# A change to a kernel

A Trainium2 kernel in Tile. Each change is traced through the code before it is run; then its result is given, and at the end why.

## The inputs

From the reference program:

~~~python
D_MODEL = 2048
BATCH = 1
SEQ = 128
DEPTH = 1
DEC_BATCH = 1
DEC_SEQ = 256
PAST_LEN = 128
GRID_W = 64
CHUNK = 128
EPS = 1e-6
M_HEADS = 4
M_DK = 256
M_DV = 256
M_WIDTH = M_HEADS * M_DV
R_HEADS = 8
R_DK = 128
R_DV = 128
R_WIDTH = R_HEADS * R_DV
ROPE_BASE = 10000.0
ROPE_FREQS = R_DK // 4
S_HEADS = 16
S_P = 64
S_GROUPS = 2
S_N = 128
S_WIDTH = S_HEADS * S_P
CONV_W = 4
CONV_CH = S_WIDTH + 2 * S_GROUPS * S_N
D_FF = 4 * D_MODEL
N_BRANCH = 3
IN_SIZES = (M_HEADS * M_DK, M_HEADS * M_DK, M_WIDTH, M_WIDTH, 2 * M_HEADS, 2 * M_HEADS,
            R_HEADS * R_DK, R_HEADS * R_DK, R_WIDTH, R_WIDTH,
            S_WIDTH, CONV_CH, 2 * S_HEADS,
            N_BRANCH * D_MODEL)
IN_COLS = sum(IN_SIZES)
kernel_name = "hybrid_mlstm_retnet_ssd_diffusion_step"
_first_inputs = setup_inputs
_narrow_inputs = setup_inputs
~~~

The reference program's inputs, by name, type and shape:

~~~text
x_prompt: float32 [1, 128, 2048]
x_sample: float32 [1, 256, 2048]
c: float32 [1, 2048]
state_mlstm_C: float32 [1, 1, 2, 4, 256, 256]
state_mlstm_n: float32 [1, 1, 2, 4, 256]
state_mlstm_m: float32 [1, 1, 2, 4]
state_ret: float32 [1, 1, 2, 8, 128, 128]
state_ssd: float32 [1, 1, 2, 16, 64, 128]
c_ctx: float32 [2048]
w_mod: float32 [1, 2048, 12288]
b_mod: float32 [1, 12288]
norm_mix_g: float32 [1, 2048]
norm_mlp_g: float32 [1, 2048]
w_in: float32 [1, 2048, 16944]
m_igate_b: float32 [1, 2, 4]
m_fgate_b: float32 [1, 2, 4]
m_norm_g: float32 [1, 1024]
r_decay: float32 [1, 2, 8]
r_norm_g: float32 [1, 1024]
s_conv_w: float32 [1, 4, 1536]
s_conv_b: float32 [1, 1536]
s_dt_bias: float32 [1, 2, 16]
s_a_log: float32 [1, 2, 16]
s_d: float32 [1, 16]
s_norm_g: float32 [1, 1024]
w_br_m: float32 [1, 1024, 2048]
w_br_r: float32 [1, 1024, 2048]
w_br_s: float32 [1, 1024, 2048]
w_out: float32 [1, 2048, 2048]
w_ff1: float32 [1, 2048, 8192]
w_ff2: float32 [1, 8192, 2048]
final_norm_g: float32 [2048]
~~~

## The kernel

This version passes the check below. Parts that the changes do not touch are left out, as marked.

~~~python
from collections import deque
from contextlib import ExitStack
import concourse.bass as bass
import concourse.tile as tile
from concourse import mybir
from concourse._compat import with_exitstack
F32 = mybir.dt.float32
F32R = mybir.dt.float32r
AF = mybir.ActivationFunctionType
ALU = mybir.AluOpType
PSUM = bass.MemoryType.PSUM
DRAM = bass.MemoryType.DRAM
D = 2048
T = 384
KT = D // 128
DFF = 8192
EPS = 1e-6
MQ, MK, MV, MO, MI = 0, 1024, 2048, 3072, 4096
RQ, RK, RV, RG = 4112, 5136, 6160, 7184
SZ, SX, SDT, GL = 8208, 9232, 10768, 10800
GRP = ((0, 0, 128), (1, 128, 384))
CW = {}
CWID = 0
for _n, _s in (("ident", 128), ("wkp", 2), ("sel2", 2), ("mm", 1), ("dm", 1), ("dmm", 1), ("sgn", 1), ("eps", 2),
               ("triU", 128), ("triL", 128), ("bigF", 128), ("bigB", 128), ("ones", 128),
               ("relF", 128), ("relB", 128), ("pqF", 128), ("pqB", 128),
               ("cosq", 128), ("sinq", 128), ("cosk", 128), ("sink", 128)):
    CW[_n] = (CWID, _s)
    CWID += _s
CW0, CW1 = CW["triU"][0], CW["relF"][0]
class Block:
    def __init__(self, kind, operand, evac, kt, post=None, pre=None, sync=False):
        self.kind, self.operand, self.evac, self.kt = kind, operand, evac, kt
        self.post, self.pre, self.sync, self.ps, self.pops = post, pre, sync, None, 0
        self.work, self.hold = [], 0
@with_exitstack
def hybrid_step(ctx: ExitStack, tc: tile.TileContext, cpack, x_prompt, x_sample, c, state_mlstm_C,
                state_mlstm_n, state_mlstm_m, state_ret, state_ssd, c_ctx, w_mod, b_mod, norm_mix_g,
                norm_mlp_g, w_in, m_igate_b, m_fgate_b, m_norm_g, r_decay, r_norm_g, s_conv_w, s_conv_b,
                s_dt_bias, s_a_log, s_d, s_norm_g, w_br_m, w_br_r, w_br_s, w_out, w_ff1, w_ff2,
                final_norm_g, y_prompt, y_sample, new_C, new_n, new_m, new_ret, new_ssd):
    nc = tc.nc
    act, dve, pool, pe, sp = nc.scalar, nc.vector, nc.gpsimd, nc.tensor, nc.sync
    RAWB, SPB = 6, 3
    class Pool:
        def __init__(self, name, side="left", space=None):
            self.st = ExitStack()
            kw = {"space": space} if space is not None else {"side": side, "reuse_waits": "tile"}
            self.p = self.st.enter_context(tc.tile_pool(name=name, bufs=1, **kw))
        def __call__(self, shape, name, bufs=1, tag=None, dt=F32):
            return self.p.tile(shape, dt, name=name, tag=tag or name, bufs=bufs)
        def close(self):
            self.st.close()
    psum = Pool("psum", space=PSUM)
    dram = Pool("dram", space=DRAM)
    cst = Pool("cst")
    strm = Pool("strm")
    hp = Pool("hp")
    P = {}
    def bank(name="sb"):
        return psum([128, 512], name, bufs=4, tag="s")
    def gbank(name="gb"):
        return psum([128, 512], name, bufs=4, tag="g")
    def raw_tile():
        return strm([128, 1024], "raw", bufs=RAWB)
    def r3(ap, a):
        return ap.rearrange("p (a b) -> p a b", a=a)
    def rnd(out, in_, **kw):
        act.activation(out=out, in_=in_, func=AF.Copy, **kw)
    def tt(eng, out, a, b, op):
        eng.tensor_tensor(out=out, in0=a, in1=b, op=op)
    def bcast(ap, axis, n):
        u = ap.unsqueeze(axis)
        s = list(u.shape)
        s[axis] = n
        return u.to_broadcast(s)
    def mm(out, l, r, start=True, stop=True):
        pe.matmul(out, l, r, start=start, stop=stop)
    def tp(out, in_):
        n = in_.shape[0]
        pe.transpose(out, in_, ident[0:n, 0:n])
    raw_list, unit_list = [], []
    raws, splits, done = {}, {}, set()
    pos = {"raw": 0, "split": 0, "used": 0}
    pend_evac, bg, delayed = [], deque(), []
    tune = {"bg": 1, "rate": 0.0, "due": 0.0, "pops": 3, "mx": 0}
    mods = deque()
    def strip(w, c0, kt, operand, evac, kind="A", row0=0, post=None, pre=None, sync=False, hold=0):
        uk, ncol = (2, 512) if kind == "B5" else (4, 256)
        blk = Block(kind, operand, evac, kt, post, pre, sync)
        blk.pops, blk.hold = tune["pops"], hold
        for k0 in range(0, kt, uk):
            a = row0 + k0 * 128
            raw_list.append((w[a:a + uk * 128, c0:c0 + ncol].rearrange("(k p) f -> p k f", p=128), uk))
            unit_list.append((blk, len(raw_list) - 1, k0, uk))
            tune["due"] += tune["rate"]
            if mods and tune["due"] >= 1:
                m = mods.popleft() + (tune["mx"],)
                tune["due"] -= 3 if m[2] == 7 else 1
                raw_list.append((mod_src(*m[:3]), 2))
                unit_list.append((Block("M", m, None, KT), len(raw_list) - 1, 0, 1))
    def raw_done(i):
        done.add(i)
        while pos["used"] in done:
            done.discard(pos["used"])
            pos["used"] += 1
    def emit_raws():
        while pos["raw"] < min(len(raw_list), pos["used"] + RAWB):
            src, nk = raw_list[pos["raw"]]
            t = raw_tile()
            sp.dma_start(out=r3(t, nk), in_=src)
            raws[pos["raw"]] = t
            pos["raw"] += 1
    def emit_splits(n):
        while pos["split"] < min(n, len(unit_list)):
            i = pos["split"]
            blk, ri, k0, uk = unit_list[i]
            emit_raws()
            while ri not in raws:
                pop_mods(1)
                emit_raws()
            if blk.kind != "M":
                s = raws.pop(ri)
                hi = strm([128, 1024], "whi", bufs=SPB, dt=F32R)
                lo = strm([128, 1024], "wlo", bufs=SPB, dt=F32R)
                rnd(hi, s)
                tt(dve, lo, s, hi.bitcast(F32), ALU.subtract)
                splits[i] = (r3(hi, uk), r3(lo, uk))
                raw_done(ri)
            pos["split"] += 1
    def flush_evac():
        for b in pend_evac:
            b.evac(b.ps)
            b.ps = None
            if b.post:
                b.post()
        pend_evac.clear()
    def later(n, fn):
        delayed.append([n, fn])
    def run_delayed(everything=False):
        cur = delayed[:]
        delayed.clear()
        for e in cur:
            e[0] -= 1
            if e[0] <= 0 or everything:
                e[1]()
            else:
                delayed.append(e)
    def bg_steps(n):
        while n and bg:
            try:
                next(bg[0])
                n -= 1
            except StopIteration:
                bg.popleft()
    def drain():
        while bg:
            bg_steps(1)
    def products(blk):
        n = blk.kt - 1
        if blk.kind == "A":
            for k, wh, wl in blk.work:
                ah, al = blk.operand(k)
                for cc in range(2):
                    o, q = blk.ps[cc][:, 0:T], slice(128 * cc, 128 * cc + 128)
                    mm(o, wh[:, q], ah, k == 0, False)
                    mm(o, wh[:, q], al, False, False)
                    mm(o, wl[:, q], ah, False, k == n)
        elif blk.kind == "B2":
            for k, wh, wl in blk.work:
                ah, al = blk.operand(k)
                for t in range(3):
                    o, q = blk.ps[t // 2][:, 256 * (t % 2):256 * (t % 2) + 256], slice(128 * t, 128 * t + 128)
                    mm(o, ah[:, q], wh, k == 0 and t == 2, False)
                    mm(o, ah[:, q], wl, False, False)
                    mm(o, al[:, q], wh, False, k == n and t > 0)
        else:
            for t in range(3):
                o, q = blk.ps[t], slice(128 * t, 128 * t + 128)
                for k, wh, wl in blk.work:
                    ah, al = blk.operand(k)
                    mm(o, ah[:, q], wh, k == 0, False)
                    mm(o, ah[:, q], wl, False, False)
                    mm(o, al[:, q], wh, False, k == n)
    def run_units():
        for i, (blk, ri, k0, uk) in enumerate(unit_list):
            if k0 == 0 and blk.sync:
                flush_evac()
            emit_splits(i + SPB)
            emit_raws()
            run_delayed()
            if k0 == 0 and blk.pre:
                blk.pre()
            if blk.kind == "M":
                mod_tile(*blk.operand, raws.pop(ri), ri)
                continue
            wh, wl = splits.pop(i)
            end = k0 + uk == blk.kt
            if k0 == 0:
                blk.ps = [gbank(), gbank()] + ([bank()] if blk.kind == "B5" else [])
                if blk.kind == "B2":
                    mm(blk.ps[0], zcol, zero, True, False)
            blk.work.extend((k0 + kk, wh[:, kk], wl[:, kk]) for kk in range(uk))
            if end or not blk.hold or k0 + blk.hold * uk < blk.kt:
                products(blk)
                blk.work = []
            bg_steps(tune["bg"])
            pop_mods(blk.pops)
            flush_evac()
            if end:
                pend_evac.append(blk)
        flush_evac()
    cp = cst([128, CW1], "cp")
    def K(n):
        o, s = CW[n]
        return cp[:, o:o + s] if o < CW1 else P["cr"][:, o - CW1:o - CW1 + s]
    ident, ones = K("ident"), K("ones")
    start = Pool("start", "right")
    xt = start([128, 3, D], "xt")
    xsrc = [x_prompt[0], x_sample[0, 0:128], x_sample[0, 128:256]]
    crow = start([32, 128], "crow")
    vr1 = start([64, 128], "vr1")
    def rows(v):
        return v.rearrange("(a b) -> a b", b=128)
    sp.dma_start(out=crow[0:16], in_=rows(c_ctx))
    sp.dma_start(out=crow[16:32], in_=rows(c[0]))
    sp.dma_start(out=cp[:, 0:CW0], in_=cpack[:, 0:CW0])
    for i in range(3):
        sp.dma_start(out=xt[:, i], in_=xsrc[i])
    for o, v in ((0, norm_mix_g[0]), (16, norm_mlp_g[0]), (32, b_mod[0, 0:D]), (48, b_mod[0, D:2 * D])):
        sp.dma_start(out=vr1[o:o + 16], in_=rows(v))
    biasv = cst([128, 1], "biasv")
    alog = cst([64, 1], "alog")
    m0 = cst([64, 1], "m0")
# ... lines 235 to 239 left out
    def colv(v):
        return v.rearrange("(a b) -> a b", b=1)
    later_loads = deque()
    def load_later(dst, src):
        later_loads.append(lambda: sp.dma_start(out=dst, in_=src))
    cs = cst([128, KT, 32], "cs")
    pool.memset(cs, 0.0)
    zero = cs[0:1].bitcast(mybir.dt.bfloat16)[:, :, 32:64]
    zcol = cs[0:1].bitcast(mybir.dt.bfloat16).rearrange("p k (m e) -> p (k m) e", e=8)[:, :, 4]
    pt = bank()
    tp(pt[:, 0:32], crow)
    for v in range(2):
        act.activation(out=cs[:, :, v], in_=pt[:, 16 * v:16 * v + 16], func=AF.Silu)
    pt = bank()
    tp(pt[:, 0:64], vr1)
    vec = cst([128, 164], "vec")
    dve.tensor_copy(out=vec[:, 0:64], in_=pt[:, 0:64])
# ... lines 257 to 262 left out
    def take_vectors(vr2, vr3):
        p = bank()
        tp(p[:, 0:84], vr2)
        tp(p[:, 84:100], vr3)
        dve.tensor_copy(out=vec[:, 64:164], in_=p[:, 0:100])
    scr_mod = dram([2, 2, D], "scr_mod")
    macc = cst([128, 2, 512], "macc")
    dq, half = deque(), []
    waiting, ready = [], set()
    def mod_src(m, q, r):
        o = m * D + 512 * q
        return w_mod[0, 256 * r:256 * r + 256, o:o + 512].rearrange("(k p) f -> p k f", p=128)
    def mod_init(m, q):
        o = m * D + 512 * q
        for v in range(2):
            sp.dma_start(out=macc[0:1, v], in_=b_mod[0:1, o:o + 512])
    def mod_begin():
        if quarters:
            m, q = quarters.popleft()
            dq.extendleft((None, None, lambda: mod_init(m, q), None, lambda: pool.memset(macc, 0.0), None, None))
    def mod_tile(m, q, r, mx, t, ri):
        t = r3(t, 2)
        def first():
            for v, kk in ((0, 0), (0, 1), (1, 0), (1, 1))[:2 + mx]:
                dve.scalar_tensor_tensor(out=macc[:, v], in0=t[:, kk], scalar=cs[:, 2 * r + kk, v:v + 1], in1=macc[:, v],
                                         op0=ALU.mult, op1=ALU.add)
            if mx < 2:
                half.append(second)
            else:
                raw_done(ri)
        def second():
            for kk in range(mx, 2):
                act.activation(out=t[:, kk], in_=t[:, kk], func=AF.Copy, scale=cs[:, 2 * r + kk, 1:2])
                tt(pool, macc[:, 1], macc[:, 1], t[:, kk], ALU.add)
            raw_done(ri)
# ... lines 298 to 300 left out
    def mod_end(m, q):
        p = bank()
        if m in (3, 4):
            for j in range(4):
                for v in range(2):
                    mm(p[:, 2 * j + v:2 * j + v + 1], macc[:, v, 128 * j:128 * j + 128], ones[:, 0:1])
            kk = slice(4 * q, 4 * q + 4)
            pv = r3(p[:, 0:8], 4)
            if m == 3:
                dve.tensor_copy(out=shF[:, kk], in_=pv)
            else:
                dve.scalar_tensor_tensor(out=scF[:, kk], in0=pv, scalar=1.0, in1=bcast(gmlp[:, kk], 2, 2),
                                         op0=ALU.add, op1=ALU.mult)
        else:
            for v in range(2):
                mm(p[32 * v:32 * v + 32], ones[:, 0:32], macc[:, v])
            row = macc[0:64, 0]
            act.copy(out=row, in_=p[0:64])
# ... lines 319 to 324 left out
    def gf_load(q):
        if "gf" not in P:
            waiting.append(q)
            return
        ready.add(q)
        for v in range(2):
            sp.dma_start(out=P["gf"][:, v, 512 * q:512 * q + 512],
                         in_=scr_mod[1, v, 512 * q:512 * q + 512].partition_broadcast(128))
    def pop_mods(n):
        while half:
            half.pop()()
        while n and dq:
            f = dq.popleft()
            if f is None:
                break
            f()
            n -= 1
# ... lines 342 to 347 left out
    for i in range(3):
        act.activation(out=junk[:, D * i:D * i + D], in_=xt[:, i], func=AF.Square, accum_out=ss[:, i:i + 1])
    act.activation(out=rst, in_=ss, func=AF.Sqrt, scale=1.0 / D, bias=K("eps")[:, 0:1])
    dve.reciprocal(out=rst, in_=rst)
    scA, shA, scF, shF = (cst([128, KT, 2], n) for n in ("scA", "shA", "scF", "shF"))
    hhi = hp([128, KT, T], "hhi", dt=F32R)
    hlo = hp([128, KT, T], "hlo", dt=F32R)
    groups = [(k, 1) for k in range(4)] + [(k, 2) for k in range(4, KT, 2)]
    NG = len(groups)
    todo, mraw, wraw, wsp, mps = deque(), {}, {}, {}, {}
    held = {"m": 0, "w": 0}
    units = [(g, u) for g in range(NG) for u in range(2 * groups[g][1])]
    for g, (k0, n) in enumerate(groups):
        seq = [("m", (g, m, hf), w_mod[0, 1024 * hf:1024 * hf + D // n, m * D + 128 * k0:m * D + 128 * k0 + 128 * n], KT // n)
               for m in (1, 0) for hf in range(n)]
        ws = [("w", (g, u), w_in[0, 128 * k0:128 * k0 + 128 * n, GL + D + 1024 // n * u:GL + D + 1024 // n * u + 1024 // n], n)
              for u in range(2 * n)]
        todo.extend(seq + ws if n == 1 else seq[0:2] + ws[0:2] + seq[2:4] + ws[2:4])
    def st_pump():
        while todo and held[todo[0][0]] < (4 if todo[0][0] == "m" else RAWB):
            kind, key, src, nk = todo.popleft()
            held[kind] += 1
            t = start([128, 2048], "mraw", bufs=4) if kind == "m" else raw_tile()
            sp.dma_start(out=r3(t, nk), in_=src.rearrange("(k p) f -> p k f", p=128))
            (mraw if kind == "m" else wraw)[key] = r3(t, nk)
    def st_scale(g):
        k0, n = groups[g]
        xi = xt[:, :, 128 * k0:128 * k0 + 128 * n]
        tt(pool, xi, xi, bcast(rst, 2, 128 * n), ALU.mult)
    def st_gemv(g, m):
# ... lines 378 to 383 left out
        for hf in range(n):
            t = mraw.pop((g, m, hf))
            nk = KT // n
            for kk in range(nk):
# ... lines 388 to 391 left out
        if m == 0:
            p = mps.pop(g)
            mps[g] = macc[:, g % 2, 0:256 * n]
            act.copy(out=mps[g], in_=p[:, 0:256 * n])
# ... lines 396 to 398 left out
    def st_vec(g):
        if g >= NG:
            return
        k0, n = groups[g]
        r = mps.pop(g)
        p = bank()
        for j in range(2 * n):
            mm(p[:, 2 * j:2 * j + 2], r[:, 128 * j:128 * j + 128], K("sel2"))
        kk = slice(k0, k0 + n)
        tt(dve, scA[:, kk], r3(p[:, 0:2 * n], n), bcast(b_sc[:, kk], 2, 2), ALU.add)
        tt(dve, scA[:, kk], scA[:, kk], bcast(gmix[:, kk], 2, 2), ALU.mult)
        tt(dve, shA[:, kk], r3(p[:, 2 * n:4 * n], n), bcast(b_sh[:, kk], 2, 2), ALU.add)
    def st_build(g):
        if g >= NG:
            return
        k0, n = groups[g]
        for k in range(k0, k0 + n):
            p = bank()
            for c_ in range(3):
                tp(p[:, 128 * c_:128 * c_ + 128], xt[:, c_, 128 * k:128 * k + 128])
            t = start([128, T], "ht", bufs=2)
            for v, a, b in GRP:
                if k % 2 or n == 1:
                    act.activation(out=t[:, a:b], in_=p[:, a:b], func=AF.Identity, scale=scA[:, k, v:v + 1],
                                   bias=shA[:, k, v:v + 1])
                else:
                    dve.tensor_scalar(out=t[:, a:b], in0=p[:, a:b], scalar1=scA[:, k, v:v + 1],
# ... lines 426 to 428 left out
    def st_split(i, eng=dve):
# ... lines 430 to 433 left out
        w = 1024 // n
        s_ = wraw.pop((g, u))
        hi = strm([128, n, w], "whi", bufs=SPB, dt=F32R)
        lo = strm([128, n, w], "wlo", bufs=SPB, dt=F32R)
        rnd(hi, s_)
        tt(eng, lo, s_, hi.bitcast(F32), ALU.subtract)
# ... lines 440 to 442 left out
    def st_half(i, half):
        g, u = units[i]
        k0, n = groups[g]
        if half:
            st_split(i + 2)
        wh, wl = wsp[i]
        nc_ = 8 // n
        for c_ in range(nc_ // 2 * half, nc_ // 2 * half + nc_ // 2):
            p = gbank()[:, 0:T]
            q = slice(128 * c_, 128 * c_ + 128)
            for kk in range(n):
                k = k0 + kk
                mm(p, wh[:, kk, q], hhi[:, k], kk == 0, False)
                mm(p, wh[:, kk, q], hlo[:, k], False, False)
                mm(p, wl[:, kk, q], hhi[:, k], False, kk == n - 1)
            a = acc[:, nc_ * u + c_]
            if g == 0:
                act.copy(out=a, in_=p)
            elif n == 1 and c_ % 2:
                t = start([128, T], "at", bufs=2)
                act.copy(out=t, in_=p)
# ... lines 464 to 469 left out
    def g_prep(hf):
        gh = strm([128, 8, 128], "gh", bufs=SPB, dt=F32R, tag="whi")
        gl_ = strm([128, 8, 128], "gl_", bufs=SPB, dt=F32R, tag="wlo")
        pool.memset(gh.bitcast(F32), 0.0)
        pool.memset(gl_.bitcast(F32), 0.0)
# ... lines 475 to 490 left out
    def st_m1(g):
        st_gemv(g, 1)
    def st_m0(g):
        st_gemv(g, 0)
    nxt = {1: {0: (st_m1, st_m0), 1: (st_vec, st_build)}, 2: {1: (st_m1,), 3: (st_m0,), 4: (st_vec,), 5: (st_build,)}}
    i = 0
    for g, (k0, n) in enumerate(groups):
        if g == 4:
            vr2, vr3 = start([84, 128], "vr2", tag="vr1"), start([16, 128], "vr3", tag="crow")
# ... lines 500 to 516 left out
        for h_ in range(4 * n):
            if g == NG - 1 and h_ in (4, 6):
                g_prep(h_ // 2 - 2)
            st_half(i + h_ // 2, h_ % 2)
# ... lines 521 to 525 left out
    def h_op(k):
        return hhi[:, k], hlo[:, k]
    gps = gbank()
    for k in range(KT):
        gh, gl_ = gates_w[k // 8]
        mm(gps[:, 0:T], gh[:, k % 8], hhi[:, k], k == 0, False)
        mm(gps[:, 0:T], gh[:, k % 8], hlo[:, k], False, False)
        mm(gps[:, 0:T], gl_[:, k % 8], hhi[:, k], False, k == KT - 1)
    for r_ in range(2):
# ... lines 535 to 548 left out
    def gates():
# ... lines 550 to 561 left out
        dve.reciprocal(out=p, in_=p)
# ... lines 563 to 595 left out
        CS = zp[0:64]
# ... lines 597 to 627 left out
        TT, E = M, u[0:64]
# ... lines 629 to 674 left out
    def m_evac_q(h):
        def f(ps):
            t = Pm([128, 2, T], "qT", bufs=2)
            for i in range(2):
                act.copy(out=t[:, i], in_=ps[i][:, 0:T])
            heads[h] = {"q": t}
        return f
    def m_evac_k(h):
        def f(ps):
            t = Pm([128, 2, T], "kT", bufs=2)
            for i in range(2):
                dve.tensor_scalar(out=t[:, i], in0=ps[i][:, 0:T], scalar1=0.0625, scalar2=None, op0=ALU.mult)
            heads[h]["k"] = t
        return f
    def m_evac_v(h):
        def f(ps):
            t = Pm([128, 3, 258], "v1", bufs=2)
            pool.memset(t[:, :, 256:258], 1.0)
            act.copy(out=t[:, 0:2, 0:256], in_=r3(ps[0], 2))
            dve.tensor_copy(out=t[:, 2, 0:256], in_=ps[1][:, 0:256])
            heads[h]["v"] = t
            bg.append(m_scan(h))
        return f
    def m_scan(h):
        H = heads.pop(h)
# ... lines 700 to 724 left out
        for d in range(2):
            W = Pm([128, T], "W", bufs=2)
# ... lines 727 to 766 left out
        for c_ in range(3):
            q = slice(128 * c_, 128 * c_ + 128)
            ps_ = []
            for d in range(2):
# ... lines 771 to 773 left out
                if c_:
                    S = C0 if c_ == 1 + d else C1
# ... lines 776 to 793 left out
        dve.reciprocal(out=sq[:, 0:3], in_=sq[:, 0:3])
# ... lines 795 to 804 left out
    def m_evac_o(h):
        def f(ps):
            if h == 3:
                drain()
            for i in range(2):
                sg = Pm([128, T], "sg", bufs=2)
                act.activation(out=sg, in_=ps[i][:, 0:T], func=AF.Sigmoid)
                tt(pool, y_m[:, 2 * h + i], y_m[:, 2 * h + i], sg, ALU.mult)
        return f
# ... lines 814 to 816 left out
    W = w_in[0]
    bg.append(gates())
    for h in range(4):
        tune.update(rate=0.65 if h else 0.0, pops=2)
# ... lines 821 to 840 left out
    SS = {}
    def s_begin():
        SS["xc"] = {}
        SS["bc"] = P["s"]([128, 4, T], "bc")
# ... lines 845 to 863 left out
            def finish():
                for i, (xp, ac) in enumerate(acs):
                    ct = 2 * j + i
                    if ct < 8 and ct % 4 == 0:
                        SS["xc"][ct // 4] = Ps([128, 4, T], "xc")
                    o = SS["xc"][ct // 4][:, ct % 4] if ct < 8 else SS["bc"][:, ct - 8]
                    act.activation(out=o[:, 0:128], in_=ac[:, 0:128], func=AF.Silu)
                    act.activation(out=o[:, 128:384], in_=ac[:, 131:387], func=AF.Silu)
                if j in (1, 3):
                    bg.append(s_scan(j // 2))
            later(1, finish)
        return f
    def s_scan(g):
        Ps, bc, y_s = P["s"], SS["bc"], P["y_s"]
        xc = SS["xc"]
        BT, CT = bc[:, g], bc[:, 2 + g]
# ... lines 880 to 882 left out
        def load(n):
            if n < 6:
                c_, d = cd[n]
                t = Cbs[n] = Ps([128, 8, 128], "Cb", bufs=5)
                r0 = 32 * d + 16 + 8 * g
                sp.dma_start(out=t, in_=scr[2, r0:r0 + 8, 128 * c_:128 * c_ + 128].partition_broadcast(128))
        def decay(n):
            c_, d = cd[n]
            t, r0 = Cbs[n], 32 * d + 16 + 8 * g
            for j in range(8):
                a = colA[:, c_, r0 + j:r0 + j + 1]
                if j < 4:
                    act.activation(out=t[:, j], in_=t[:, j], func=AF.Relu, scale=-1.0, bias=a)
                else:
                    dve.tensor_scalar(out=t[:, j], in0=t[:, j], scalar1=a, scalar2=0.0, op0=ALU.subtract, op1=ALU.min)
            act.activation(out=t[:, 0:4], in_=t[:, 0:4], func=AF.Exp, scale=-1.0)
            act.activation(out=t[:, 4:8], in_=t[:, 4:8], func=AF.Exp)
        def weigh(n):
            c_, d = cd[n]
            t = Cbs[n]
            tt(dve, t, t, bcast(cbm[:, d, 128 * c_:128 * c_ + 128], 1, 8), ALU.mult)
            xd = xds[n] = Ps([128, 512], "xd", bufs=4, tag="t2")
            tt(pool, r3(xd, 8), r3(xtok[:, c_], 8), bcast(colC[:, c_, hd[d]], 2, 64), ALU.mult)
        def pipe(n):
            if n < 6:
                decay(n)
            if 1 <= n <= 6:
                weigh(n - 1)
            if n >= 3 and n % 2:
                outs((n - 3) // 2)
            load(n + 2)
# ... lines 914 to 992 left out
        for j in range(4):
            p_ = bank()
            i = 4 * g + j
            for c_ in range(3):
                tp(p_[:, 128 * c_:128 * c_ + 128], ys[:, c_, 128 * j:128 * j + 128])
            act.copy(out=y_s[:, i], in_=p_[:, 0:T])
            if j % 2:
                yield
    def s_evac_z(j):
        def f(ps):
# ... lines 1003 to 1008 left out
            for i in range(2):
# ... lines 1010 to 1013 left out
                s2 = Ps([128, T], "s2_", bufs=2, tag="ac")
                act.activation(out=sqs if ct == 0 else s2, in_=y_s[:, ct], func=AF.Square)
                if ct:
                    tt(pool, sqs, sqs, s2, ALU.add)
                pool.tensor_scalar(out=y_s[:, ct], in0=y_s[:, ct], scalar1=gs[:, ct:ct + 1], scalar2=None, op0=ALU.mult)
        return f
    def s_end():
        p_ = bank()
        mm(p_[:, 0:T], ones, SS["sqs"])
        run_delayed(True)
        P["s"].close()
        P["hl"] = Pool("hl", "right")
        Rs = P["Rs"] = P["hl"]([128, T], "Rs")
        act.activation(out=Rs, in_=p_[:, 0:T], func=AF.Sqrt, scale=1.0 / 1024, bias=K("eps")[:, 0:1])
        dve.reciprocal(out=Rs, in_=Rs)
        P["yhi"] = P["hl"]([128, 8, T], "yhi", dt=F32R)
        P["ylo"] = [None] * 8
        P["r"] = Pool("pr", "right")
        r_begin()
        yield
    tune["rate"] = 0.0
    strip(W, SX + 1024, KT, h_op, s_conv(4))
    strip(W, SX + 1280, KT, h_op, s_conv(5))
    for j in range(4):
        strip(W, SX + 256 * j, KT, h_op, s_conv(j))
    ahead = set((1, j) for j in range(8))
    def gate_ahead(b, j, pool_, tag):
        def f(ps):
            for i in range(2):
                sg = P[pool_]([128, T], "ga_", bufs=2, tag=tag)
                act.activation(out=sg, in_=ps[i][:, 0:T], func=AF.Sigmoid)
                later(1, lambda i=i, sg=sg: sp.dma_start(out=scr_g[b * KT + 2 * j + i], in_=sg))
        ahead.add((b, j))
        strip(W, GL + b * D + 256 * j, KT, h_op, f)
    tune.update(rate=0.25, pops=2, mx=2)
    for j in range(4):
        gate_ahead(0, j, "s", "ac")
    for j in range(4):
        strip(W, SZ + 256 * j, KT, h_op, s_evac_z(j), post=(lambda: bg.append(s_end())) if j == 3 else None)
    RR = {}
    def r_begin():
        Pr = P["r"]
        P["cr"] = Pr([128, CWID - CW1], "cr")
        sp.dma_start(out=P["cr"], in_=cpack[:, CW1:])
        act.activation(out=lg, in_=lg, func=AF.Exp)
        dve.tensor_scalar(out=lg, in0=lg, scalar1=-1.0, scalar2=None, op0=ALU.mult)
        RR["wk"], RR["g128"] = Pr([128, 16], "wk"), Pr([128, 16], "g128")
        for d in range(2):
            act.activation(out=RR["wk"][:, 8 * d:8 * d + 8], in_=lg[:, 8 * d:8 * d + 8], func=AF.Exp,
                           scale=K("wkp")[:, d:d + 1])
        act.activation(out=RR["g128"], in_=lg, func=AF.Exp, scale=128.0)
    def r_tok(ps):
        return [ps[0][:, 0:256], ps[0][:, 256:512], ps[1][:, 0:256]]
    def r_evac_qk(p, which):
        def f(ps):
            Pr = P["r"]
            t = Pr([128, 3, 256], which + "tok", bufs=2)
            src = r_tok(ps)
            act.activation(out=t[:, 0], in_=src[0], func=AF.Copy, scale=1.0 if which == "q" else 128.0 ** -0.5)
            for c_ in (1, 2):
                cos, sin = (K(n + which)[:, 64 * c_ - 64:64 * c_] for n in ("cos", "sin"))
# ... lines 1075 to 1084 left out
    def r_evac_v(p):
        def f(ps):
            t = P["r"]([128, 3, 256], "vtok", bufs=2)
            src = r_tok(ps)
            for c_ in range(3):
                act.copy(out=t[:, c_], in_=src[c_])
            heads[p]["v"] = t
            bg.append(r_scan(p))
        return f
    def r_scan(p):
        Pr = P["r"]
        Hd = heads.pop(p)
        qt, kt, v = Hd["q"], Hd["k"], Hd["v"]
        s0 = Pr([128, 2, 2, 128], "s0")
        for hh in range(2):
# ... lines 1100 to 1104 left out
        def decay(hh):
            h = 2 * p + hh
            Dm, e2 = Pr([128, 128], "Dm", bufs=2), Pr([128, 128], "e2")
            act.activation(out=Dm, in_=K("relF"), func=AF.Exp, scale=lg[:, h:h + 1])
            act.activation(out=e2, in_=K("relB"), func=AF.Exp, scale=lg[:, 8 + h:9 + h])
            tt(pool, Dm, Dm, K("triU"), ALU.mult)
            tt(pool, e2, e2, K("triL"), ALU.mult)
            tt(pool, Dm, Dm, e2, ALU.add)
            wq = Pr([128, 2, 128], "wq", bufs=2)
            for d, n in ((0, "pqF"), (1, "pqB")):
                act.activation(out=wq[:, d], in_=K(n), func=AF.Exp, scale=lg[:, 8 * d + h:8 * d + h + 1])
            Dms.append(Dm)
            wqs.append(wq)
        def squares(hh):
            jk = Pr([128, T], "jk", tag="sg", bufs=2)
            tt(dve, jk, o[:, hh], o[:, hh], ALU.mult)
            dve.tensor_reduce(out=rs[:, 3 * hh:3 * hh + 3], in_=r3(jk, 3), axis=mybir.AxisListType.X, op=ALU.add)
        for hh in range(2):
            h = 2 * p + hh
            hs = slice(128 * hh, 128 * hh + 128)
            if hh == 0:
                decay(0)
            else:
                squares(0)
            qT, kT = Pr([128, T], "qT"), Pr([128, T], "kT")
            for src, dst in ((qt, qT), (kt, kT)):
                p_ = bank()
                for c_ in range(3):
                    tp(p_[:, 128 * c_:128 * c_ + 128], src[:, c_, hs])
                act.copy(out=dst, in_=p_[:, 0:T])
            yield
# ... lines 1136 to 1138 left out
            for c_ in range(3):
                q = slice(128 * c_, 128 * c_ + 128)
                mm(sT[:, q], kT[:, q], qT[:, q])
            PT = Pr([128, T], "PT")
# ... lines 1143 to 1148 left out
            for d in range(2):
                for a, c_ in ((0, 0), (1, 1 + d)):
                    act.activation(out=vw[:, d, a], in_=v[:, c_, hs], func=AF.Copy,
                                   scale=RR["wk"][:, 8 * d + h:8 * d + h + 1])
            yield
            for d in range(2):
                for a, c_ in ((0, 0), (1, 1 + d)):
                    i = 2 * a + d
                    mm(u[:, 128 * i:128 * i + 128], kt[:, c_, hs], vw[:, d, a])
            so = Pr([128, 2, 128], "so", bufs=2)
            act.copy(out=so, in_=r3(u[:, 0:256], 2))
# ... lines 1160 to 1166 left out
            for c_ in range(3):
                q = slice(128 * c_, 128 * c_ + 128)
                mm(op[:, q], PT[:, q], v[:, c_, hs], True, c_ == 0)
                if c_:
                    for d in range(2):
                        S = s0[:, hh, d] if c_ == 1 + d else s1[:, d]
                        mm(op[:, q], qs[:, d, 128 * c_ - 128:128 * c_], S, False, d == 1)
            act.copy(out=o[:, hh], in_=op[:, 0:T])
            yield
        squares(1)
        yield
        act.activation(out=rs[:, 0:6], in_=rs[:, 0:6], func=AF.Sqrt, scale=1.0 / 128, bias=K("eps")[:, 0:1])
        dve.reciprocal(out=rs[:, 0:6], in_=rs[:, 0:6])
        for hh in range(2):
            tt(pool, r3(o[:, hh], 3), r3(o[:, hh], 3), bcast(rs[:, 3 * hh:3 * hh + 3], 2, 128), ALU.mult)
        yield
        yield
        for hh in range(2):
            i = 2 * p + hh
            p_ = bank()
            for c_ in range(3):
                tp(p_[:, 128 * c_:128 * c_ + 128], o[:, hh, 128 * c_:128 * c_ + 128])
            RR[i] = P["hl"]([128, T], "y_r", tag="ylo%d" % i)
            act.activation(out=RR[i], in_=p_[:, 0:T], func=AF.Copy, scale=gr[:, i:i + 1])
        yield
    def y_split(i, src):
        rnd(P["yhi"][:, i], src)
        if P["ylo"][i] is None:
            P["ylo"][i] = P["hl"]([128, T], "ylo%d" % i, dt=F32R)
        tt(dve, P["ylo"][i], src, P["yhi"][:, i].bitcast(F32), ALU.subtract)
    def r_evac_g(p):
        def f(ps):
            if p == 3:
                drain()
            for i in range(2):
                sg = P["r"]([128, T], "sg", bufs=2)
                act.activation(out=sg, in_=ps[i][:, 0:T], func=AF.Silu)
                tt(pool, sg, sg, RR[2 * p + i], ALU.mult)
                later(1, lambda i=i, sg=sg: y_split(2 * p + i, sg))
        return f
    def r_end():
        run_delayed(True)
        P["r"].close()
        P["g"] = Pool("pg", "right")
        P["mg"] = P["g"]([128, KT, T], "mg")
        g_load(0)
        g_load(1)
    tune.update(rate=0.35, pops=2, mx=2)
    for p in range(4):
        strip(W, RQ + 256 * p, KT, h_op, r_evac_qk(p, "q"), "B2")
        strip(W, RK + 256 * p, KT, h_op, r_evac_qk(p, "k"), "B2")
        strip(W, RV + 256 * p, KT, h_op, r_evac_v(p), "B2")
    for p in range(4):
        strip(W, RG + 256 * p, KT, h_op, r_evac_g(p), post=r_end if p == 3 else None)
    def y_op(k):
        return P["yhi"][:, k], P["ylo"][k]
    GG = {}
    seq = [(1, j) for j in range(8)] + [(0, j) for j in (4, 5, 6, 7, 0, 1, 2, 3)] + [(2, j) for j in range(8)]
    def g_load(n):
        if n < len(seq) and seq[n] in ahead:
            b, j = seq[n]
            sg = GG[n] = P["g"]([128, 2, T], "sg", bufs=3)
            o = b * KT + 2 * j
            sp.dma_start(out=sg, in_=scr_g[o:o + 2].rearrange("k p t -> p k t"))
    def g_evac(n):
        def f(ps):
            sg = GG[n] = P["g"]([128, 2, T], "sg", bufs=3)
            for i in range(2):
                act.activation(out=sg[:, i], in_=ps[i][:, 0:T], func=AF.Sigmoid)
                if seq[n][0] == 2:
                    tt(pool, sg[:, i], sg[:, i], P["Rs"], ALU.mult)
        return f
    def b_evac(n):
        def f(ps):
            b, j = seq[n]
            mg, sg = P["mg"], GG.pop(n)
            for i in range(2):
                k = 2 * j + i
                if b == 1:
                    tt(dve, mg[:, k], ps[i][:, 0:T], sg[:, i], ALU.mult)
                else:
                    tt(dve, sg[:, i], ps[i][:, 0:T], sg[:, i], ALU.mult)
                    tt(pool, mg[:, k], mg[:, k], sg[:, i], ALU.add)
            g_load(n + 2)
        return f
    def load_branch(src):
        def g():
            for i in range(0, 8, 2):
                y_split(i, src[:, i])
                y_split(i + 1, src[:, i + 1])
                if i < 6:
                    yield
        drain()
        bg.append(g())
        bg_steps(1)
    def mh_begin():
        hp.close()
        P["mh"] = Pool("mh", "left")
        P["mhi"] = P["mh"]([128, KT, T], "mhi", dt=F32R)
        P["mlo"] = P["mh"]([128, KT, T], "mlo", dt=F32R)
        for k in range(14):
            mg_split(k)
    def mg_split(k):
        rnd(P["mhi"][:, k], P["mg"][:, k])
        tt(dve, P["mlo"][:, k], P["mg"][:, k], P["mhi"][:, k].bitcast(F32), ALU.subtract)
    def merged_end():
        mg_split(14)
        mg_split(15)
        P["g"].close()
        P["hl"].close()
        P["ys"].close()
        ypm.close()
        gt.close()
        x2_begin()
        yield
    tune.update(rate=0.65, pops=2, mx=0)
    after = {7: lambda: load_branch(y_m), 15: lambda: load_branch(P["y_s"]), 23: lambda: bg.append(merged_end())}
    for n, (b, j) in enumerate(seq):
        if (b, j) not in ahead:
            strip(W, GL + b * D + 256 * j, KT, h_op, g_evac(n), post=mh_begin if n == 23 else None)
        strip((w_br_m, w_br_r, w_br_s)[b][0], 256 * j, 8, y_op, b_evac(n), post=after.get(n))
    tune.update(rate=0.5, pops=2)
    def x2_begin():
        P["x"] = Pool("px", "right")
        x2 = P["x2"] = P["x"]([128, 3, D], "x2")
        for i in range(3):
            later(2 * i + 1, lambda i=i: sp.dma_start(out=x2[:, i], in_=xsrc[i]))
        P["o"] = Pool("po", "right")
        ga = P["ga"] = P["o"]([128, 2, D], "ga")
        for v in range(2):
            later(2 * v + 2, lambda v=v: sp.dma_start(out=ga[:, v], in_=scr_mod[0, v].partition_broadcast(128)))
        P["sso"] = P["o"]([128, 3, 4], "sso")
        P["r2"] = P["o"]([128, 3], "r2")
        dve.memset(P["r2"], 1.0)
        P["xa"] = P["o"]([128, KT, T], "xa")
    def m_op(k):
        return P["mhi"][:, k], P["mlo"][:, k]
    def o_evac(n):
        def f(ps):
            x2, ga = P["x2"], P["ga"]
            q = slice(512 * n, 512 * n + 512)
            for i in range(3):
                t = P["o"]([128, 512], "to", bufs=3)
                tt(dve, t, ps[i], ga[:, min(i, 1), q], ALU.mult)
                tt(pool, x2[:, i, q], x2[:, i, q], t, ALU.add)
                later(2, lambda i=i, t=t: act.activation(out=t, in_=x2[:, i, q], func=AF.Square,
                                                         accum_out=P["sso"][:, i, n:n + 1]))
            bg.append(x2_turn(n))
        return f
    def turn(k, p):
        for v, a, b in GRP:
            act.activation(out=P["xa"][:, k, a:b], in_=p[:, a:b], func=AF.Copy, scale=scF[:, k, v:v + 1])
    def x2_turn(n):
        for k in range(4 * n, 4 * n + 4):
            yield
            p = bank()
            for i in range(3):
                tp(p[:, 128 * i:128 * i + 128], P["x2"][:, i, 128 * k:128 * k + 128])
            turn(k, p)
    def o_last(ps):
        x2, ga, o, r = P["x2"], P["ga"], P["o"], P["r2"]
        q = slice(1536, D)
        act.activation(out=r, in_=r, func=AF.Sqrt)
        tb = [gbank(), gbank(), bank(), bank()]
        rbp = bank()
        dg = o([128, 3, 128], "dg2")
        def close_tokens(i):
            t = o([128, 512], "to", bufs=3)
            tt(dve, t, ps[i], ga[:, min(i, 1), q], ALU.mult)
            tt(dve, x2[:, i, q], x2[:, i, q], t, ALU.add)
            act.activation(out=t, in_=x2[:, i, q], func=AF.Square, accum_out=P["sso"][:, i, 3:4])
            for j in range(4):
                tp(tb[j][:, 128 * i:128 * i + 128], x2[:, i, 1536 + 128 * j:1664 + 128 * j])
        for i in range(3):
            close_tokens(i)
        dve.tensor_reduce(out=r, in_=P["sso"], axis=mybir.AxisListType.X, op=ALU.add)
        act.activation(out=r, in_=r, func=AF.Sqrt, scale=1.0 / D, bias=K("eps")[:, 0:1])
        dve.reciprocal(out=r, in_=r)
        for i in range(3):
            dve.tensor_scalar(out=dg[:, i], in0=ident, scalar1=r[:, i:i + 1], scalar2=None, op0=ALU.mult)
            mm(rbp[:, 128 * i:128 * i + 128], ones, dg[:, i])
        for j in range(4):
            turn(12 + j, tb[j])
        rb = o([128, T], "rb")
        P["mh"].close()
        P["h2"] = Pool("h2", "left")
        hi = P["h2i"] = P["h2"]([128, KT, T], "h2i", dt=F32R)
        lo = P["h2l"] = P["h2"]([128, KT, T], "h2l", dt=F32R)
        xa = P["xa"]
        def make(ks):
            for k in ks:
                if k > 1 and k % 4:
                    tt(pool, xa[:, k], xa[:, k], rb, ALU.mult)
                else:
                    tt(dve, xa[:, k], xa[:, k], rbp[:, 0:T], ALU.mult)
                for v, a, b in GRP:
                    act.activation(out=hi[:, k, a:b], in_=xa[:, k, a:b], func=AF.Identity, bias=shF[:, k, v:v + 1])
                if k == 0:
                    act.copy(out=rb, in_=rbp[:, 0:T])
                for v, a, b in GRP:
                    dve.scalar_tensor_tensor(out=lo[:, k, a:b], in0=xa[:, k, a:b], scalar=shF[:, k, v:v + 1],
                                             in1=hi[:, k, a:b].bitcast(F32), op0=ALU.add, op1=ALU.subtract)
        def rest():
            make(range(6, 10))
            yield
            make(range(10, 14))
            yield
            make(range(14, 16))
            o.close()
            P["f"] = Pool("pf", "right")
            P["gf"] = P["f"]([128, 2, D], "gf")
            for n in waiting:
                gf_load(n)
            P["ahi"] = P["f"]([128, KT, T], "ahi", dt=F32R)
            P["alo"] = P["f"]([128, KT, T], "alo", dt=F32R)
            P["ssf"] = P["f"]([128, 3, 4], "ssf")
            P["rf"] = P["f"]([128, 3], "rf")
            dve.memset(P["rf"], 1.0)
            yield
        make(range(2))
        emit_splits(pos["split"] + 1)
        make(range(2, 6))
        bg.append(rest())
    for n in range(4):
        if n == 3:
            tune["rate"] = 0.0
        strip(w_out[0], 512 * n, KT, m_op, o_last if n == 3 else o_evac(n), "B5")
    def h2_op(k):
        return P["h2i"][:, k], P["h2l"][:, k]
    def a_op(k):
        return P["ahi"][:, k], P["alo"][:, k]
    def f1_evac(j):
        def f(ps):
            t = [P["f"]([128, T], "tr", bufs=2, tag="t2") for i in range(2)]
            for i in range(2):
                act.activation(out=t[i], in_=ps[i][:, 0:T], func=AF.Relu)
                tt(dve, t[i], t[i], t[i], ALU.mult)
            for i in range(2):
                k = 2 * j + i
                rnd(P["ahi"][:, k], t[i])
                tt(dve, P["alo"][:, k], t[i], P["ahi"][:, k].bitcast(F32), ALU.subtract)
        return f
    def f2_evac(fc, n):
        def f(ps):
            x2 = P["x2"]
            q = slice(512 * n, 512 * n + 512)
            assert n in ready
            for i in range(3):
                t = P["f"]([128, 512], "t2", bufs=2)
                tt(dve, t, ps[i], P["gf"][:, min(i, 1), q], ALU.mult)
                tt(pool, x2[:, i, q], x2[:, i, q], t, ALU.add)
            if fc == 3:
                later(2, lambda: f2_square(n))
        return f
    def f2_square(n):
        x2, q = P["x2"], slice(512 * n, 512 * n + 512)
        for i in range(3):
            act.activation(out=P["e"]([128, 512], "sj", bufs=2), in_=x2[:, i, q], func=AF.Square,
                           accum_out=P["ssf"][:, i, n:n + 1])
            tt(pool, x2[:, i, q], x2[:, i, q], P["fg"][:, q], ALU.mult)
    def f2_last(ps):
        x2, r = P["x2"], P["rf"]
        q = slice(1536, D)
        dst = [y_prompt[0], y_sample[0, 0:128], y_sample[0, 128:256]]
        act.activation(out=r, in_=r, func=AF.Sqrt)
        for i in range(3):
            c_ = r[:, i:i + 1]
            t = P["f"]([128, 512], "t2", bufs=2)
            tt(dve, t, ps[i], P["gf"][:, min(i, 1), q], ALU.mult)
            tt(dve, x2[:, i, q], x2[:, i, q], t, ALU.add)
            act.activation(out=t, in_=x2[:, i, q], func=AF.Square, accum_out=P["ssf"][:, i, 3:4])
            dve.tensor_reduce(out=c_, in_=P["ssf"][:, i], axis=mybir.AxisListType.X, op=ALU.add)
            act.activation(out=c_, in_=c_, func=AF.Sqrt, scale=1.0 / D, bias=K("eps")[:, 0:1])
            dve.reciprocal(out=c_, in_=c_)
            rnd(x2[:, i, 0:1024], x2[:, i, 0:1024], scale=c_)
            dve.tensor_scalar(out=x2[:, i, 1024:1536], in0=x2[:, i, 1024:1536], scalar1=c_, scalar2=None, op0=ALU.mult)
            dve.scalar_tensor_tensor(out=x2[:, i, q], in0=x2[:, i, q], scalar=c_, in1=P["fg"][:, q],
                                     op0=ALU.mult, op1=ALU.mult)
            for a, b in ((0, 1024), (1024, D)):
                sp.dma_start(out=dst[i][:, a:b], in_=x2[:, i, a:b])
    def h2_end():
        P["h2"].close()
        P["e"] = Pool("pe", "left")
        P["fg"] = P["e"]([128, D], "fg")
        sp.dma_start(out=P["fg"], in_=final_norm_g.partition_broadcast(128))
    for fc in range(4):
        for j in range(8):
            tune.update(rate=0.8 if j else 0.0, pops=2 if j else 0)
            strip(w_ff1[0], 2048 * fc + 256 * j, KT, h2_op, f1_evac(j), sync=fc == 0 and j == 0,
                  post=h2_end if fc == 3 and j == 7 else None)
        for n in range(4):
            end = fc == 3 and n == 3
            strip(w_ff2[0], 512 * n, KT, a_op, f2_last if end else f2_evac(fc, n), "B5", row0=2048 * fc, hold=3 if end else 0)
    assert not mods
    run_units()
# ... lines 1462 to 1469 left out
_INS = ["x_prompt", "x_sample", "c", "state_mlstm_C", "state_mlstm_n", "state_mlstm_m", "state_ret", "state_ssd",
        "c_ctx", "w_mod", "b_mod", "norm_mix_g", "norm_mlp_g", "w_in", "m_igate_b", "m_fgate_b", "m_norm_g",
        "r_decay", "r_norm_g", "s_conv_w", "s_conv_b", "s_dt_bias", "s_a_log", "s_d", "s_norm_g", "w_br_m",
        "w_br_r", "w_br_s", "w_out", "w_ff1", "w_ff2", "final_norm_g"]
_OUTS = [((1, 128, 2048), "float32"), ((1, 256, 2048), "float32"), ((1, 1, 2, 4, 256, 256), "float32"),
         ((1, 1, 2, 4, 256), "float32"), ((1, 1, 2, 4), "float32"), ((1, 1, 2, 8, 128, 128), "float32"),
         ((1, 1, 2, 16, 64, 128), "float32")]
def _constants():
# ... lines 1478 to 1480 left out
    def put(n, v):
        o, s = CW[n]
        cp[:, o:o + s] = v
    j, i = np.meshgrid(np.arange(128), np.arange(128), indexing="ij")
    put("ident", j == i)
    put("triU", j <= i)
    put("triL", j >= i)
# ... lines 1488 to 1492 left out
    put("pqB", 128 - i)
    put("ones", 1.0)
    inv = f(10000.0) ** (-np.arange(32, dtype=f) / f(32))
    pos = np.arange(256)
# ... lines 1497 to 1509 left out
    put("sgn", np.where(p < 64, 1.0, -1.0))
    put("eps", EPS)
    return cp
def kernel(**inputs):
    import numpy as _np
    import concourse.bacc as _bacc
    import concourse.tile as _tile
    from concourse import mybir as _mybir
    from concourse.bass_utils import run_bass_kernel_spmd as _run
    nc = _bacc.Bacc("TRN2", target_bir_lowering=False, num_devices=1)
    arrays, args = {}, []
    for name in ["cpack"] + _INS:
        a = _constants() if name == "cpack" else _np.ascontiguousarray(inputs[name])
        arrays[f"in_{name}_dram"] = a
        args.append(nc.dram_tensor(f"in_{name}_dram", a.shape, _mybir.dt.from_np(a.dtype), kind="ExternalInput").ap())
    for i, (shape, dtype) in enumerate(_OUTS):
        dt = _mybir.dt.from_np(_np.dtype(dtype))
        args.append(nc.dram_tensor(f"out_{i}_dram", shape, dt, kind="ExternalOutput").ap())
# ... lines 1528 to 1533 left out
~~~

## The check

Each version is built for the chip and then run in the instruction-level simulator with its race detector on. The run must end, and the outputs must be finite and agree with the reference within bounds. A version can fail by a data race, a semaphore race, a deadlock, NaN or inf, wrong values, a read of memory that it has not written, or a refusal by the build. The simulator fills memory that was never written with NaN and refuses most reads of bytes that still belong to an earlier tile. Tile gives a tile its slot at its first write; tiles of one tag take their slots in the order in which the code first writes them, while other ready work may be reordered; a deadlock over slots is found when the kernel is built.

## Change 1, to the kernel above

~~~diff
--- before.py
+++ after.py
@@ -32,7 +32,7 @@
     def __init__(self, kind, operand, evac, kt, post=None, pre=None, sync=False):
         self.kind, self.operand, self.evac, self.kt = kind, operand, evac, kt
         self.post, self.pre, self.sync, self.ps, self.pops = post, pre, sync, None, 0
-        self.work, self.hold = [], 0
+        self.work, self.hold, self.each = [], 0, None
 @with_exitstack
 def hybrid_step(ctx: ExitStack, tc: tile.TileContext, cpack, x_prompt, x_sample, c, state_mlstm_C,
                 state_mlstm_n, state_mlstm_m, state_ret, state_ssd, c_ctx, w_mod, b_mod, norm_mix_g,
@@ -85,10 +85,10 @@
     pend_evac, bg, delayed = [], deque(), []
     tune = {"bg": 1, "rate": 0.0, "due": 0.0, "pops": 3, "mx": 0}
     mods = deque()
-    def strip(w, c0, kt, operand, evac, kind="A", row0=0, post=None, pre=None, sync=False, hold=0):
+    def strip(w, c0, kt, operand, evac, kind="A", row0=0, post=None, pre=None, sync=False, hold=0, each=None):
         uk, ncol = (2, 512) if kind == "B5" else (4, 256)
         blk = Block(kind, operand, evac, kt, post, pre, sync)
-        blk.pops, blk.hold = tune["pops"], hold
+        blk.pops, blk.hold, blk.each = tune["pops"], hold, each
         for k0 in range(0, kt, uk):
             a = row0 + k0 * 128
             raw_list.append((w[a:a + uk * 128, c0:c0 + ncol].rearrange("(k p) f -> p k f", p=128), uk))
@@ -182,11 +182,16 @@
                     mm(o, ah[:, q], wh, k == 0, False)
                     mm(o, ah[:, q], wl, False, False)
                     mm(o, al[:, q], wh, False, k == n)
+                if blk.each and blk.work[-1][0] == n:
+                    blk.each(t, o)
     def run_units():
         for i, (blk, ri, k0, uk) in enumerate(unit_list):
             if k0 == 0 and blk.sync:
                 flush_evac()
-            emit_splits(i + SPB)
+            room = i + SPB
+            if blk.each:
+                room = min(room, i + (blk.kt - k0) // uk + SPB - blk.hold)
+            emit_splits(room)
             emit_raws()
             run_delayed()
             if k0 == 0 and blk.pre:
@@ -1323,30 +1328,37 @@
             for i in range(3):
                 tp(p[:, 128 * i:128 * i + 128], P["x2"][:, i, 128 * k:128 * k + 128])
             turn(k, p)
-    def o_last(ps):
+    def o_each(i, ps):
         x2, ga, o, r = P["x2"], P["ga"], P["o"], P["r2"]
         q = slice(1536, D)
-        act.activation(out=r, in_=r, func=AF.Sqrt)
-        tb = [gbank(), gbank(), bank(), bank()]
-        rbp = bank()
-        dg = o([128, 3, 128], "dg2")
-        def close_tokens(i):
-            t = o([128, 512], "to", bufs=3)
-            tt(dve, t, ps[i], ga[:, min(i, 1), q], ALU.mult)
-            tt(dve, x2[:, i, q], x2[:, i, q], t, ALU.add)
-            act.activation(out=t, in_=x2[:, i, q], func=AF.Square, accum_out=P["sso"][:, i, 3:4])
+        if i == 0:
+            act.activation(out=r, in_=r, func=AF.Sqrt)
+            P["tb"] = [gbank(), gbank(), bank(), bank()]
+            P["rbp"] = bank()
+            P["dg2"] = o([128, 3, 128], "dg2")
+        else:
+            o_turn(i - 1)
+        r_ = r[:, i:i + 1]
+        t = o([128, 512], "to", bufs=3)
+        tt(dve, t, ps, ga[:, min(i, 1), q], ALU.mult)
+        tt(dve, x2[:, i, q], x2[:, i, q], t, ALU.add)
+        act.activation(out=t, in_=x2[:, i, q], func=AF.Square, accum_out=P["sso"][:, i, 3:4])
+        dve.tensor_reduce(out=r_, in_=P["sso"][:, i], axis=mybir.AxisListType.X, op=ALU.add)
+        act.activation(out=r_, in_=r_, func=AF.Sqrt, scale=1.0 / D, bias=K("eps")[:, 0:1])
+        dve.reciprocal(out=r_, in_=r_)
+        dve.tensor_scalar(out=P["dg2"][:, i], in0=ident, scalar1=r_, scalar2=None, op0=ALU.mult)
+        if i == 2:
+            o_turn(2)
+    def o_turn(i):
+        q = slice(128 * i, 128 * i + 128)
+        for j in range(4):
+            tp(P["tb"][j][:, q], P["x2"][:, i, 1536 + 128 * j:1664 + 128 * j])
+        mm(P["rbp"][:, q], ones, P["dg2"][:, i])
+        if i == 0:
             for j in range(4):
-                tp(tb[j][:, 128 * i:128 * i + 128], x2[:, i, 1536 + 128 * j:1664 + 128 * j])
-        for i in range(3):
-            close_tokens(i)
-        dve.tensor_reduce(out=r, in_=P["sso"], axis=mybir.AxisListType.X, op=ALU.add)
-        act.activation(out=r, in_=r, func=AF.Sqrt, scale=1.0 / D, bias=K("eps")[:, 0:1])
-        dve.reciprocal(out=r, in_=r)
-        for i in range(3):
-            dve.tensor_scalar(out=dg[:, i], in0=ident, scalar1=r[:, i:i + 1], scalar2=None, op0=ALU.mult)
-            mm(rbp[:, 128 * i:128 * i + 128], ones, dg[:, i])
-        for j in range(4):
-            turn(12 + j, tb[j])
+                act.activation(out=P["xa"][:, 12 + j, q], in_=P["tb"][j][:, q], func=AF.Copy, scale=scF[:, 12 + j, 0:1])
+    def o_last(ps):
+        o, tb, rbp = P["o"], P.pop("tb"), P.pop("rbp")
         rb = o([128, T], "rb")
         P["mh"].close()
         P["h2"] = Pool("h2", "left")
@@ -1355,6 +1367,10 @@
         xa = P["xa"]
         def make(ks):
             for k in ks:
+                if k == 2:
+                    for j in range(4):
+                        act.activation(out=xa[:, 12 + j, 128:384], in_=tb[j][:, 128:384], func=AF.Copy,
+                                       scale=scF[:, 12 + j, 1:2])
                 if k > 1 and k % 4:
                     tt(pool, xa[:, k], xa[:, k], rb, ALU.mult)
                 else:
@@ -1390,7 +1406,8 @@
     for n in range(4):
         if n == 3:
             tune["rate"] = 0.0
-        strip(w_out[0], 512 * n, KT, m_op, o_last if n == 3 else o_evac(n), "B5")
+        strip(w_out[0], 512 * n, KT, m_op, o_last if n == 3 else o_evac(n), "B5", hold=2 if n == 3 else 0,
+              each=o_each if n == 3 else None)
     def h2_op(k):
         return P["h2i"][:, k], P["h2l"][:, k]
     def a_op(k):
~~~

### Trace

1. Hunks in order.
 - `Block.__init__` gains `each = None`.
 - `strip` gains `each=None` and stores it beside `hold`.
 - `products`, B5 branch: after the k loop of token tile `t`, `blk.each(t, o)` runs if the work list ends at k = n.
 - `run_units`: the bound for `emit_splits` becomes `room`. Tags `whi`/`wlo` (3 slots) are touched.
 - `o_last` is divided into `o_each`, `o_turn` and a shorter `o_last`. Touched: `tb` (2 of tag g, 2 of tag s), `rbp` (tag s), `dg2`, `to`, `sso`, `r2`, `x2`, `xa[12..15]`.
 - `make`: at k == 2, columns 128:384 of `xa[12..15]` are written from `tb`.
 - The last w_out strip gets `hold=2` and `each=o_each`.

2. When do products run in the last w_out block? kt = 16 and uk = 2, so units u = 0..7 have k0 = 0,2,..,14. The condition is `end or not blk.hold or k0 + blk.hold * uk < blk.kt`, that is k0 + 4 < 16. u = 0..5 run at once. At u = 6, 16 < 16 is false, so its two entries stay in `work`. u = 7 is the end and runs k = 12..15. `blk.work = []` sits under the same condition, so nothing is lost or repeated. Start is k == 0 in u = 0 and stop is k == 15 in u = 7; each bank accumulates as one group.

3. Does `each` fire once per tile? `blk.work[-1][0] == n` with n = 15: at u = 0 the last k is 1, at u = 5 it is 11, at u = 7 it is 15. So `o_each(0)`, `(1)`, `(2)` each run once, after the stop matmul of their bank. The argument `o` is `blk.ps[t]`, [128, 512], the same shape as the old `ps[i]`. The final ff2 block has `each` None.

4. Could the held weight tiles starve `whi` and `wlo`? Let the block start at unit index b. `room = min(i+3, i + (16-k0)//2 + 1)`. u = 0: min(b+3, b+9) = b+3. u = 5: min(i+3, i+4) = i+3, emitting u = 7. u = 6: min(i+3, i+3), emitting index b+8, the first ff1 unit. Its tile takes the slot of u = 5, whose matmuls have been written by then. u = 7: min(i+3, i+2) = b+9, which adds nothing. So u = 6, 7 and b+8 fill the three slots, and no fourth split is written before the readers of u = 6. The pending M units are a possible offset: `tune["rate"]` is 0.0 for n == 3 and `due` is below 1 after each half-step addition and subtraction, so no M unit falls inside the block.

5. After the block, index b+8 has `sync`, so `flush_evac` calls `o_last`, where `emit_splits(pos["split"] + 1)` writes b+9 into the slot of u = 6, already consumed. Then `emit_splits(b+11)` writes b+10 into the slot of u = 7. `splits.pop(b+8)` finds its entry from u = 6. Raw tiles are released by `raw_done` at the split, not at the product, so `hold` does not pin them.

6. PSUM slots. Tag g: `blk.ps[0]`, `blk.ps[1]`, `tb[0]`, `tb[1]` make 4. Tag s: `blk.ps[2]`, `tb[2]`, `tb[3]`, `rbp` make 4. Block n = 2 was evacuated at the flush in u = 0. Is `x2_turn(2)` still taking banks? It is appended in that flush; its first step only yields, then one bank per unit, the last in u = 5. It is exhausted before `o_each(0)` in u = 7.

7. New interval: after `o_each(2)`, u = 7 still runs `bg_steps(1)` and `pop_mods(2)`, and a `mod_end` may ask for `p = bank()` while `tb[2]`, `tb[3]` and `rbp` are live. The fourth s slot is that of `blk.ps[2]`, whose last reader is `tt(dve, t, ps, ga[...])` in `o_each(2)`, written earlier. The request can be met. The printed part of `mod_end` uses its bank inside one call; the rest is left out. The same slot serves any `pop_mods(1)` reached through `emit_splits` in `o_last`. The next `gbank()` pair comes with ff1 and takes the slots of `ps[0]` and `ps[1]`; `tb` has its last readers in `make(range(2, 6))`, before that.

8. Statistics. `o_each(i)` reduces `P["sso"][:, i]`, four columns. Who writes them? `o_evac(0..2)` through `later(2, ...)`; for n = 2 the call is registered in u = 0 and fires in u = 2's `run_delayed`. Column 3 is written by the Square with `accum_out` just above the reduce. `r` was memset to 1.0 and the whole-tile Sqrt occurs only at i == 0, before any `r_` is written, so it cannot disturb a finished value. The reduce of [128, 4] to [128, 1], the Sqrt with bias, the reciprocal and the `tensor_scalar` into `dg2[:, i]` give the same per-token value as the former [128, 3, 4] form. All these operands are in SBUF, apart from one PSUM input in the multiply.

9. `o_turn(i)` order on TensorE: `o_each(1)` calls `o_turn(0)` after tile 1's matmuls, `o_each(2)` calls `o_turn(1)`, then `o_turn(2)` comes at its end. `x2[:, i, 1536:]` and `dg2[:, i]` are written by VectorE in `o_each(i)` before each call, and Tile makes the waits. No VectorE or ScalarE instruction of `o_each(i)` waits for a later TensorE one, so there is no cycle.

10. Do the transposes into one bank damage each other? By the Trainium skill's PSUM page a first write clears the written bits of the bank, not the data, and nothing here accumulates across the three column ranges of `tb[j]` or `rbp`. Every `rbp[:, q]` is a start-and-stop matmul. The early ScalarE read of `tb[j][:, 0:128]` sits beside later TensorE writes at columns 128:384 of the same bank. That would be a collision if it were unordered; Tile serializes same-bank accesses of two engines within a tensor, which orders it.

11. `xa[12..15]` coverage: columns 0:128 are written in `o_turn(0)` with `scF[..., 0:1]`, columns 128:384 in `make` at k == 2 with `scF[..., 1:2]`. `GRP` is (0, 0, 128), (1, 128, 384), so the scales match. Readers of k = 12..15 are `make(range(10, 14))` and `make(range(14, 16))` in `rest`, appended afterwards. Nothing is read early.

12. Is `scF[:, 12:16]` written before its read, now ahead of one `pop_mods`? `mod_end(4, 3)` writes it. The quarter order is in left-out lines. No M unit falls in this block and its seven earlier units each pop up to two items, so a completion landing exactly in the last pop has no printed support. `shF` is still first read in `o_last`.

13. `o_last`: `P.pop("tb")` and `P.pop("rbp")` were set by `o_each(0)`. `rb` is written at k == 0, before its first pool reader at k == 2 + 1 = 3 (k = 2 also takes the `k > 1 and k % 4` branch, still after k == 0). `P["mh"].close()` stands after all products, as its tiles' readers are in u = 7. `dg2` and `rb` come from `o`, closed only in `rest`. Tag `to` needs three tiles; the three of `o_evac(2)` had their last access in u = 2.

14. Weighed: the riskiest new points are the two held weight units, closed by `SPB - blk.hold` in `room`, and the early use of four s banks, closed by `ps[2]` having its last reader in `o_each(2)`. The partial `xa` writes are completed at k == 2. The residual doubt is the unseen quarter order for `scF`. The forecast is that the version builds, ends and agrees with the reference.

Verdict before the run: it passes the check (chance of passing: 90 in 100).

### Result

The version passed the check. It also gave the right result on a Trainium2 chip.

## Why change 1 passed

A near version deadlocked:

~~~text
DeadlockException: Deadlock detected!
Tile whi_16072 (needed by I-16074, InstActivation from kernel.py::69) is waiting for a slot of tag 'whi' (without tag= or offset=, a tile's tag is its name) of pool 'strm' (bufs=3); all of that tag's slots are held by whi_15997, whi_16028, whi_16060.
Tile raw_16076 (needed by I-16077, InstDMACopy from kernel.py::111) is waiting for a slot of tag 'raw' (without tag= or offset=, a tile's tag is its name) of pool 'strm' (bufs=6); all of that tag's slots are held by raw_15932, raw_15938, raw_15966, raw_16001, raw_16032, raw_16064.
If the tiles on a line above must be live at the same time, raise bufs= for their tag or give some of them another tag.
[cut]
~~~

From that version to this one:

~~~diff
--- before.py
+++ after.py
@@ -189,5 +189,8 @@
             if k0 == 0 and blk.sync:
                 flush_evac()
-            emit_splits(i + SPB)
+            room = i + SPB
+            if blk.each:
+                room = min(room, i + (blk.kt - k0) // uk + SPB - blk.hold)
+            emit_splits(room)
             emit_raws()
             run_delayed()
@@ -1404,5 +1407,5 @@
         if n == 3:
             tune["rate"] = 0.0
-        strip(w_out[0], 512 * n, KT, m_op, o_last if n == 3 else o_evac(n), "B5", hold=3 if n == 3 else 0,
+        strip(w_out[0], 512 * n, KT, m_op, o_last if n == 3 else o_evac(n), "B5", hold=2 if n == 3 else 0,
               each=o_each if n == 3 else None)
     def h2_op(k):
~~~

The risky place is the three slots of `whi`/`wlo`: `hold` keeps the last units' tiles unread while `emit_splits` runs ahead. Call the block's units u = 0..7.

With `hold=2`, u = 5 is multiplied at once and only u = 6 waits for u = 7. At u = 6 the next block's first split takes u = 5's freed slot. At u = 7, `room` is i + 1 + 3 - 2 = i + 2, so nothing more is split before `products`.

The near version had `hold=3` and plain `emit_splits(i + SPB)`. Units 5, 6 and 7 kept all three slots until the products of u = 7. Yet at u = 6 the bound i + 3 asked for a fourth split. The message shows this: `whi_16072` waits for three held slots, needed by an InstActivation, likely `rnd(hi, s)`. The raw wait likely follows, since raws are freed by their splits.

The cycle likely closes through `each`: token tile 2's reads of unit 5 follow `o_turn(0)` on TensorE, which needs ScalarE's Sqrt, written behind the blocked `rnd`.

The final ff2 block also has `hold=3`, but no unit follows it. The rule, from the code and the message: a split may take a slot only if its old reads do not depend on work behind that split.

The trace in hindsight. Step 4 decided it: its bounds recount correctly, b+8 is the last split before the held products, and it takes the slot of u = 5.

Step 13 is false in "before its first pool reader at k == 2 + 1 = 3": `k > 1 and k % 4` is already true at k = 2, as its own parenthesis admits. The order still holds, since `rb` is written at k = 0.

Steps 7 and 12 rested on left-out parts of `mod_end` and the quarter order. The pass settles for the simulator that `scF` was ready for the earlier read; the chip result was right as well. Step 4 did not spell out that `hold=2` without the cap would split b+9 at u = 7 before u = 6 was read (not run).

To carry over. When a change defers the reads of streamed tiles, count at each deferred unit the tiles held plus those the prefetch writes before the reads, against `bufs`, and check whether those reads depend on engine work behind the blocked write.
